# Shared starting credit for the vector engine's "free" semaphores and the matching tensor-engine wait thresholds

A Trainium2 kernel in raw Bass, reviewed for correctness before it was run.

## The reference

~~~python
import math
import jax, jax.numpy as jnp
from jax import lax
import numpy as np
D_MODEL = 2048
BATCH = 1
SEQ = 256
DEPTH = 2
HEAD_DIM = 128
SB_HEADS = D_MODEL // HEAD_DIM
DIL_CONFIGS = ((128, 1), (512, 4), (2048, 16))
N_DIL_GROUPS = len(DIL_CONFIGS)
DIL_HEADS_PER_GROUP = 6
DIL_HEADS = N_DIL_GROUPS * DIL_HEADS_PER_GROUP
D_FF = -(-(8 * D_MODEL) // (3 * 256)) * 256
BLOCK_Q = 128
ROPE_THETA = 10000.0
LN_EPS = 1e-5
DEEPNORM_ALPHA = (2.0 * DEPTH) ** 0.25
DEEPNORM_BETA = (8.0 * DEPTH) ** -0.25
N_SB_LAYERS = (DEPTH + 1) // 2
N_DIL_LAYERS = DEPTH // 2
kernel_name = 'stickbreak_dilated_deepnorm_hybrid'
def layer_norm(x, g, b):
    xf = x.astype(jnp.float32)
    mu = jnp.mean(xf, axis=-1, keepdims=True)
    var = jnp.mean(jnp.square(xf - mu), axis=-1, keepdims=True)
    y = (xf - mu) * lax.rsqrt(var + LN_EPS) * g.astype(jnp.float32) + b.astype(jnp.float32)
    return y.astype(x.dtype)
def rope_tables(seq_len, dim):
    pos = jnp.arange(seq_len, dtype=jnp.float32)
    inv_freq = ROPE_THETA ** (-jnp.arange(0, dim, 2, dtype=jnp.float32) / dim)
    ang = pos[:, None] * inv_freq[None, :]
    return jnp.cos(ang), jnp.sin(ang)
def apply_rope(x, cos, sin):
    xf = x.astype(jnp.float32)
    x1, x2 = jnp.split(xf, 2, axis=-1)
    c = cos[None, :, None, :]
    s = sin[None, :, None, :]
    return jnp.concatenate([x1 * c - x2 * s, x1 * s + x2 * c], axis=-1).astype(x.dtype)
def stick_breaking_attention(q, k, v):
    b, s, h, d = q.shape
    n_blocks = s // BLOCK_Q
    scale = 1.0 / math.sqrt(d)
    kpos = jnp.arange(s)
    def block(i):
        t0 = i * BLOCK_Q
        qb = lax.dynamic_slice_in_dim(q, t0, BLOCK_Q, axis=1)
        z = jnp.einsum('bqhd,bkhd->bhqk', qb, k, preferred_element_type=jnp.float32) * scale
        qpos = t0 + jnp.arange(BLOCK_Q)
        causal = kpos[None, :] < qpos[:, None]
        log_stay = jnp.where(causal, jax.nn.log_sigmoid(-z), 0.0)
        later = lax.cumsum(log_stay, axis=3, reverse=True) - log_stay
        w = jnp.where(causal, jnp.exp(jax.nn.log_sigmoid(z) + later), 0.0)
        o = jnp.einsum('bhqk,bkhd->bqhd', w, v.astype(jnp.float32))
        return o.astype(q.dtype)
    out = lax.map(block, jnp.arange(n_blocks))
    return jnp.moveaxis(out, 0, 1).reshape(b, s, h, d)
def dilated_window_attention(q, k, v, window, dilation):
    b, s, h, d = q.shape
    n_keys = window // dilation + 1
    n_blocks = s // BLOCK_Q
    scale = 1.0 / math.sqrt(d)
    steps = dilation * jnp.arange(n_keys)
    def block(i):
        t0 = i * BLOCK_Q
        qpos = t0 + jnp.arange(BLOCK_Q)
        idx = qpos[:, None] - steps[None, :]
        valid = idx >= 0
        flat = jnp.maximum(idx, 0).reshape(-1)
        kg = jnp.take(k, flat, axis=1).reshape(b, BLOCK_Q, n_keys, h, d)
        vg = jnp.take(v, flat, axis=1).reshape(b, BLOCK_Q, n_keys, h, d)
        qb = lax.dynamic_slice_in_dim(q, t0, BLOCK_Q, axis=1)
        sc = jnp.einsum('bqhd,bqmhd->bhqm', qb, kg, preferred_element_type=jnp.float32) * scale
        sc = jnp.where(valid[None, None], sc, -jnp.inf)
        m = jnp.max(sc, axis=-1, keepdims=True)
        p = jnp.exp(sc - m)
        den = jnp.sum(p, axis=-1)
        o = jnp.einsum('bhqm,bqmhd->bqhd', p, vg.astype(jnp.float32))
        o = o / jnp.transpose(den, (0, 2, 1))[..., None]
        lse = jnp.transpose(m[..., 0] + jnp.log(den), (0, 2, 1))
        return o.astype(q.dtype), lse
    o, lse = lax.map(block, jnp.arange(n_blocks))
    o = jnp.moveaxis(o, 0, 1).reshape(b, s, h, d)
    lse = jnp.moveaxis(lse, 0, 1).reshape(b, s, h)
    return o, lse
def stick_breaking_mixer(x, w_qkv, w_o):
    b, s, _ = x.shape
    qkv = (x @ w_qkv).reshape(b, s, 3, SB_HEADS, HEAD_DIM)
    o = stick_breaking_attention(qkv[:, :, 0], qkv[:, :, 1], qkv[:, :, 2])
    return o.reshape(b, s, SB_HEADS * HEAD_DIM) @ w_o
def dilated_mixer(x, w_qkv, w_o, cos, sin):
    b, s, _ = x.shape
    qkv = (x @ w_qkv).reshape(b, s, 3, N_DIL_GROUPS, DIL_HEADS_PER_GROUP, HEAD_DIM)
    outs, lses = [], []
    for g, (window, dilation) in enumerate(DIL_CONFIGS):
        q = apply_rope(qkv[:, :, 0, g], cos, sin)
        k = apply_rope(qkv[:, :, 1, g], cos, sin)
        o, lse = dilated_window_attention(q, k, qkv[:, :, 2, g], window, dilation)
        outs.append(o)
        lses.append(lse)
    share = jax.nn.softmax(jnp.stack(lses, axis=0), axis=0)
    o = jnp.stack(outs, axis=0) * share[..., None].astype(x.dtype)
    o = jnp.moveaxis(o, 0, 2).reshape(b, s, DIL_HEADS * HEAD_DIM)
    return o @ w_o
def swiglu(x, w_gate_up, w_down):
    gate, up = jnp.split(x @ w_gate_up, 2, axis=-1)
    return (jax.nn.silu(gate) * up) @ w_down
def setup_inputs(seed: int = 0) -> dict:
    key = jax.random.key(seed)
    ks = jax.random.split(key, 12)
    f32 = jnp.float32
    sb_w = SB_HEADS * HEAD_DIM
    dil_w = DIL_HEADS * HEAD_DIM
    sb_col_scale = jnp.concatenate([jnp.ones((2 * sb_w,), f32), jnp.full((sb_w,), DEEPNORM_BETA, f32)])
    dil_col_scale = jnp.concatenate([jnp.ones((2 * dil_w,), f32), jnp.full((dil_w,), DEEPNORM_BETA, f32)])
    x = jax.random.normal(ks[0], (BATCH, SEQ, D_MODEL), f32)
    w_qkv_sb = jax.random.normal(ks[1], (N_SB_LAYERS, D_MODEL, 3 * sb_w), f32) * (D_MODEL ** -0.5) * sb_col_scale
    w_o_sb = jax.random.normal(ks[2], (N_SB_LAYERS, sb_w, D_MODEL), f32) * (sb_w ** -0.5) * DEEPNORM_BETA
    w_qkv_dil = jax.random.normal(ks[3], (N_DIL_LAYERS, D_MODEL, 3 * dil_w), f32) * (D_MODEL ** -0.5) * dil_col_scale
    w_o_dil = jax.random.normal(ks[4], (N_DIL_LAYERS, dil_w, D_MODEL), f32) * (dil_w ** -0.5) * DEEPNORM_BETA
    ln_mix_g = 1.0 + 0.02 * jax.random.normal(ks[5], (DEPTH, D_MODEL), f32)
    ln_mix_b = 0.02 * jax.random.normal(ks[6], (DEPTH, D_MODEL), f32)
    w_gate_up = jax.random.normal(ks[7], (DEPTH, D_MODEL, 2 * D_FF), f32) * (D_MODEL ** -0.5)
    w_down = jax.random.normal(ks[8], (DEPTH, D_FF, D_MODEL), f32) * (D_FF ** -0.5) * DEEPNORM_BETA
    ln_ffn_g = 1.0 + 0.02 * jax.random.normal(ks[9], (DEPTH, D_MODEL), f32)
    ln_ffn_b = 0.02 * jax.random.normal(ks[10], (DEPTH, D_MODEL), f32)
    return {'x': x, 'w_qkv_sb': w_qkv_sb, 'w_o_sb': w_o_sb, 'w_qkv_dil': w_qkv_dil, 'w_o_dil': w_o_dil,
            'ln_mix_g': ln_mix_g, 'ln_mix_b': ln_mix_b, 'w_gate_up': w_gate_up, 'w_down': w_down,
            'ln_ffn_g': ln_ffn_g, 'ln_ffn_b': ln_ffn_b}
def reference(x, w_qkv_sb, w_o_sb, w_qkv_dil, w_o_dil, ln_mix_g, ln_mix_b, w_gate_up, w_down, ln_ffn_g, ln_ffn_b):
    cos, sin = rope_tables(x.shape[1], HEAD_DIM)
    for i in range(DEPTH):
        j = i // 2
        if i % 2 == 0:
            mixed = stick_breaking_mixer(x, w_qkv_sb[j], w_o_sb[j])
        else:
            mixed = dilated_mixer(x, w_qkv_dil[j], w_o_dil[j], cos, sin)
        x = layer_norm(DEEPNORM_ALPHA * x + mixed, ln_mix_g[i], ln_mix_b[i])
        x = layer_norm(DEEPNORM_ALPHA * x + swiglu(x, w_gate_up[i], w_down[i]), ln_ffn_g[i], ln_ffn_b[i])
    return x
_drawn_inputs = setup_inputs
def setup_inputs(seed=0):
    import zlib
    import numpy as np
    out = dict(_drawn_inputs(seed))
    spreads = {}
    factors = {'w_o_dil': 2.834}
    for name, (base, spread) in spreads.items():
        noise = np.random.default_rng([zlib.crc32(name.encode()), seed]).standard_normal(out[name].shape)
        drawn = base * np.exp(spread * noise) if base else spread * noise
        out[name] = __import__('jax').numpy.asarray(drawn.astype(out[name].dtype))
    for name, factor in factors.items():
        out[name] = (out[name] * factor).astype(out[name].dtype)
    return out
~~~

## The kernel before

This version passed the check below.

Parts that the change does not touch are left out, as marked.

~~~python
import math
from contextlib import ExitStack
import numpy as np
import concourse.bass as bass
from concourse import mybir
F32 = mybir.dt.float32
F32R = mybir.dt.float32r
ALU = mybir.AluOpType
ACT = mybir.ActivationFunctionType
AX = mybir.AxisListType
P = 128
SEQ = 256
TT = SEQ // P
D = 2048
KT = D // P
HD = 128
SB_HEADS = D // HD
DIL = ((128, 1), (512, 4), (2048, 16))
G = len(DIL)
HPG = 6
DIL_HEADS = G * HPG
FF = -(-(8 * D) // (3 * 256)) * 256
FKT = FF // P
DEPTH = 2
ALPHA = (2.0 * DEPTH) ** 0.25
EPS = 1e-5
SCALE = 1.0 / math.sqrt(HD)
THETA = 10000.0
COLS = 512
GH = COLS // HD
GROUPS = SB_HEADS // GH
PAIRS = FF // COLS
OUTC = D // COLS
NEG = -1e30
PIECES = TT * OUTC
POOL_PIECES = 2
OUT_ORDER = (2, 0, 3, 4, 1, 5, 6, 7)
SLOTS = 4
class Phase:
    def __init__(self, prev, bodies, cpb, nk, units_per_load, ncols, inc=16, slots=None):
        self.prev, self.bodies, self.cpb, self.nk, self.ncols, self.inc = prev, bodies, cpb, nk, ncols, inc
        self.n = len(nk)
        self.nb = self.n * cpb
        self.k0 = [sum(nk[:u]) for u in range(self.n)]
        self.slot = slots or [u % SLOTS for u in range(self.n)]
# ... lines 46 to 51 left out
        self.fills = [sum(l % SLOTS == s for l in range(self.loads)) for s in range(SLOTS)]
        self.u0 = prev.u0 + prev.bodies * prev.nb if prev else 0
        self.c0 = prev.c0 + prev.bodies * prev.cpb if prev else 0
        self.f0 = [prev.f0[s] + prev.fills[s] * prev.inc * prev.bodies * prev.cpb if prev else 0 for s in range(SLOTS)]
    def unit(self, body, ub):
        return body * self.nb + self.u0 + ub
    def chunk(self, body, ub):
        return body * self.cpb + self.c0 + ub // self.n
# ... lines 60 to 64 left out
    def ring_before(self, body, ub, first):
# ... lines 66 to 70 left out
        if before is None:
            return None
        last = [v for v in range(before.n) if before.slot[v] == self.slot[u]][-1]
        return start - before.n + last + 1
    def raw_before(self, body, cb, l, first):
        start = self.unit(body, cb * self.n)
# ... lines 77 to 79 left out
        if before is None:
            return None
        last = [m for m in range(before.loads) if m % SLOTS == l % SLOTS][-1]
        return start - before.n + before.end_of[last]
TWO8 = [2] * 8
PA = Phase(None, GROUPS, 3, TWO8, [2] * 4, COLS)
PB = Phase(PA, OUTC, 1, TWO8, [2] * 4, COLS)
PC = Phase(PB, PAIRS, 2, TWO8, [2] * 4, COLS)
DOWN_SLOTS = [u % SLOTS for u in range(FKT // 2 - 2)] + [2, 3]
PD = Phase(PC, OUTC, 1, [2] * (FKT // 2), [2] * (FKT // 4), COLS, slots=DOWN_SLOTS)
PE_ = Phase(PD, HPG, 3, TWO8, [2] * 4, G * HD, inc=16 * G)
PF = Phase(PE_, OUTC, 1, [2, 1] * HPG, [2] * HPG, COLS)
PG = Phase(PF, PAIRS, 2, TWO8, [2] * 4, COLS)
PH = Phase(PG, OUTC, 1, [2] * (FKT // 2), [2] * (FKT // 4), COLS, slots=DOWN_SLOTS)
def build(nc, x, w_qkv_sb, w_o_sb, w_qkv_dil, w_o_dil, ln_mix_g, ln_mix_b, w_gate_up, w_down, ln_ffn_g, ln_ffn_b,
          tri, rope, masks, out):
    ctx = ExitStack()
    with ctx:
        def sb(name, shape, dt=F32):
            return ctx.enter_context(nc.sbuf_tensor(name, shape, dt))
        def sem(name):
            return ctx.enter_context(nc.semaphore(name))
# ... lines 102 to 115 left out
        rstd = sb("rstd", [P, TT])
        mx = sb("mx", [P, TT])
        den = sb("den", [P, TT])
        rden = sb("rden", [P, TT])
# ... lines 120 to 149 left out
        TRI = SEQ + P
# ... lines 151 to 155 left out
        GC = G * HD
# ... lines 157 to 161 left out
        SC = G * P + G * SEQ
# ... lines 163 to 170 left out
        bank = [ctx.enter_context(nc.psum_tensor(f"bank{i}", [P, COLS], F32)) for i in range(8)]
        MAIN, UP, TRB, YB = bank[0:2], bank[2:4], bank[4:6], bank[6:8]
        Z = UP
# ... lines 174 to 206 left out
        turned_act = sem("turned_act")
        turned_dve = sem("turned_dve")
        z_done = sem("z_done")
        abs_done = sem("abs_done")
        exp_done = sem("exp_done")
        log_done = sem("log_done")
        stay_done = sem("stay_done")
        stay_masked = sem("stay_masked")
        later_done = sem("later_done")
        w_done = sem("w_done")
        w_masked = sem("w_masked")
        o_done = sem("o_done")
        o_hi_done = sem("o_hi_done")
        o_free = sem("o_free")
        d_free = [sem("d_free0"), sem("d_free1")]
        rope_parts = sem("rope_parts")
        roped = sem("roped")
        d_turned = sem("d_turned")
        d_turned_act = sem("d_turned_act")
        d_turned_dve = sem("d_turned_dve")
        scores_done = sem("scores_done")
        scores_masked = sem("scores_masked")
        max_done = sem("max_done")
        p_done = sem("p_done")
        rden_done = sem("rden_done")
        p_scaled = sem("p_scaled")
        p_turned = sem("p_turned")
        pT_act = sem("pT_act")
        pT_dve = sem("pT_dve")
        do_done = sem("do_done")
        do_hi_done = sem("do_hi_done")
        do_lo_done = sem("do_lo_done")
        silu_done = [sem(f"silu_done{l}") for l in range(DEPTH)]
        h_done = [sem(f"h_done{l}") for l in range(DEPTH)]
        h_turned = [sem(f"h_turned{l}") for l in range(DEPTH)]
        ht_hi_done = [sem(f"ht_hi_done{l}") for l in range(DEPTH)]
        ht_lo_done = [sem(f"ht_lo_done{l}") for l in range(DEPTH)]
        IN_BODY = dict(score=1, mask=3, top=4, exp=5, norm=6, turn=9, take=11, turn2=12, take2=14, pv=15, hi=17, lo=18)
        AT_END = dict(score=1, mask=3, top=3, exp=4, norm=5, turn=6, take=7, turn2=8, take2=9, pv=9, hi=10, lo=10)
        WARM_STATS, WARM_NORM, WARM_SPLIT, WARM_START = 20, 6, 10, 10
        def x_rounds(ev, ub):
            if ev == 0:
                return [ub] if ub < KT // 2 else []
            return [0, 1] if ub == 3 else [ub - 2] if 3 < ub < KT // 2 + 2 else []
        rows_k = "(k p) n -> p k n"
        def gb_col(ln, which, kt):
            return (ln % 2) * 64 + which * 32 + (ln // 2) * KT + kt
        def gb_rows_of(ln):
            gain, bias = (ln_mix_g, ln_mix_b) if ln % 2 == 0 else (ln_ffn_g, ln_ffn_b)
            return gain[ln // 2:ln // 2 + 1, :], bias[ln // 2:ln // 2 + 1, :]
        block = ctx.enter_context(nc.Block())
        @block.sync
        def _(sp):
            def load(ph, body, cb, l, first, source):
                before = ph.raw_before(body, cb, l, first)
                if before is not None:
                    sp.wait_ge(lo_done, before)
                u = ph.first_of[l]
                k0, nk = ph.k0[u], sum(ph.nk[u:ph.end_of[l]])
                dst = raw[:, l % SLOTS, 0:nk * ph.ncols].rearrange("p (k n) -> p k n", k=nk)
                for d, s in source(body, cb, l, k0, nk, dst):
                    sp.dma_start(d, s).then_inc(raw_full[l % SLOTS], 16)
            def walk(ph, source):
                for cb in range(ph.cpb):
                    for l in range(ph.loads):
                        load(ph, 0, cb, l, True, source)
                with sp.Fori(1, ph.bodies) as i:
                    for cb in range(ph.cpb):
                        for l in range(ph.loads):
                            load(ph, i, cb, l, False, source)
            def plain(w, col):
                def source(body, cb, l, k0, nk, dst):
                    rows = w[k0 * P:(k0 + nk) * P, bass.ds(col(body, cb), COLS)]
                    return [(dst, rows.rearrange(rows_k, p=P))]
                return source
            def dilated_qkv(body, cb, l, k0, nk, dst):
                for g in range(G):
                    col = body * HD + (cb * DIL_HEADS + g * HPG) * HD
                    rows = w_qkv_dil[0, k0 * P:(k0 + nk) * P, bass.ds(col, HD)]
                    yield dst[:, :, g * HD:(g + 1) * HD], rows.rearrange(rows_k, p=P)
            def dilated_out(body, cb, l, k0, nk, dst):
                by_head = w_o_dil[0].rearrange("(g h p) n -> h p g n", g=G, h=HPG)
                return [(dst, by_head[l, :, :, bass.ds(body * COLS, COLS)])]
            sp.dma_start(consts[:, :, :], tri).then_inc(consts_in, 16)
# ... lines 291 to 321 left out
        def _(pe):
            def unit(ph, body, ub, a_hi, a_lo, banks, free=None):
                u, w = ub % ph.n, ph.ncols
                pe.wait_ge(lo_done, ph.unit(body, ub) + 1)
                for tt in range(TT):
                    if free is not None:
                        pe.wait_ge(*free[tt])
                    for kk in range(ph.nk[u]):
                        col = slice(kk * w, (kk + 1) * w)
# ... lines 331 to 373 left out
            def sb_later(g, h, z):
# ... lines 375 to 377 left out
                nc.tensor.matmul(z[:, P:SEQ], negones, s_buf[:, h, SEQ:TRI], start=False, stop=True,
                                 skip_group_check=True).then_inc(later_done, 1)
            def sb_values(g, h, o, free=None):
                pe.wait_ge(w_masked, g * GH + h + 1)
                pe.wait_ge(sb_free[0], g * 3 + 3)
                pe.wait_ge(sb_free[1], g * 3 + 3)
                if free is not None:
                    pe.wait_ge(o_free, free)
                cols = slice(h * HD, (h + 1) * HD)
                nc.tensor.matmul(o[:, 0:SEQ], sv[:, 0, cols], ew_buf[:, h, 0:SEQ], start=True, stop=False,
# ... lines 388 to 402 left out
            def sb_body(i, first):
                for ub in range(PA.nb):
                    part = ub // PA.n
                    if first and part == 0:
                        x_before(0, ub)
                    free = None
                    if ub % PA.n == 0 and not (first and part == 0):
                        free = [(sb_free[tt], i * 3 + part) for tt in range(TT)]
                    unit(PA, i, ub, xt_hi, xt_lo, MAIN, free)
                    if first and ub == 9:
                        pe.wait_ge(rows_in, 64)
                        nc.tensor.transpose(YB[1][:, 0:P], gb_rows[:, :], ident).then_inc(gbT_made, 1)
                    if not first:
                        h, step = divmod(ub - 1, 4)
                        if ub >= 1 and step == 0 and h < GH:
                            sb_scores(i - 1, h, Z[h % 2])
                        h, step = divmod(ub - 4, 4)
                        if ub >= 4 and step == 0 and h < GH:
                            sb_later(i - 1, h, Z[h % 2])
                        h, step = divmod(ub - 7, 4)
                        if ub >= 7 and step == 0 and h < GH:
                            sb_values(i - 1, h, YB[h % 2], free=(i - 1) * GH + h + 1)
                    if ub == 17:
                        sb_turn(i, 0, sq)
                    if ub == 20:
                        sb_turn(i, 1, sk)
            pe.wait_ge(consts_in, 16)
            sb_body(0, True)
            with pe.Fori(1, GROUPS) as i:
                sb_body(i, False)
            def y_chunk(ph, ln, c, a_hi, a_lo, first, ub):
                free = None
                if ub == 0 and not first:
                    free = [(y_added, c * 2 + (8 * ln - 1 + tt)) for tt in range(TT)]
                unit(ph, c, ub, a_hi, a_lo, YB, free)
            def y_rest(ph, ln, a_hi, a_lo):
                with pe.Fori(1, OUTC) as c:
                    for ub in range(ph.nb):
                        y_chunk(ph, ln, c, a_hi, a_lo, False, ub)
            last = GROUPS - 1
            pe.wait_ge(o_free, GH * last + 2)
            pe.wait_ge(turned_act, GROUPS * 2)
            pe.wait_ge(turned_dve, GROUPS * 2)
            for h in range(GH):
                sb_scores(last, h, Z4[h])
            for ub in range(PB.nb):
                if ub >= 6:
                    pe.wait_ge(o_free, GH * last + 2 + 2 * (ub - 6) + 2)
                y_chunk(PB, 0, 0, ot_hi, ot_lo, True, ub)
                for h in range(GH):
                    if ub == 3:
                        sb_later(last, h, Z4[h])
                    if ub == 4:
                        sb_values(last, h, MAIN[h // 2][:, (h % 2) * SEQ:(h % 2 + 1) * SEQ])
            y_rest(PB, 0, ot_hi, ot_lo)
            def turn_h(l, c):
                pe.wait_ge(h_done[l], c * 2 + 2)
                pe.wait_ge(ht_lo_done[l], c * 2)
                for r in range(2):
                    for kk in range(2):
                        for tt in range(TT):
                            k = 2 * r + kk
                            t = nc.tensor.transpose(TRB[r][:, (2 * kk + tt) * P:(2 * kk + tt + 1) * P],
                                                    stg[:, tt, k * P:(k + 1) * P], ident)
                    t.then_inc(h_turned[l], 1)
            def pair(ph, l, ev, c, first):
                for ub in range(ph.nb):
                    if first:
                        x_before(ev, ub)
                    banks = (MAIN, UP)[ub // ph.n]
                    free = None
                    if ub % ph.n == 0 and not first:
                        read = (silu_done, h_done)[ub // ph.n][l]
                        free = [(read, c * 2 - 1 + tt) for tt in range(TT)]
                    unit(ph, c, ub, xt_hi, xt_lo, banks, free)
                    if ub == 4 and not first:
                        turn_h(l, c - 1)
            def swiglu(pg, pd, l):
                ev = 2 * l + 1
                pair(pg, l, ev, 0, True)
                with pe.Fori(1, PAIRS) as c:
                    pair(pg, l, ev, c, False)
                for ub in range(pd.nb):
                    if ub == 0:
                        pe.wait_ge(ht_lo_done[l], 2 * (PAIRS - 1))
                    if ub >= pd.nb - 2:
                        pe.wait_ge(ht_lo_done[l], 2 * (PAIRS - 1) + ub - (pd.nb - 2) + 1)
                    y_chunk(pd, 2 * l + 1, 0, arena_hi, arena_lo, True, ub)
                    if ub == 4:
                        turn_h(l, PAIRS - 1)
                y_rest(pd, 2 * l + 1, arena_hi, arena_lo)
            swiglu(PC, PD, 0)
            def d_turn(i, part, src):
                pe.wait_ge(roped, i * 4 + 2 * part + 2)
                if part == 1:
                    pe.wait_ge(d_turned_act, i * 2 + 1)
                    pe.wait_ge(d_turned_dve, i * 2 + 1)
                for g in range(G):
                    for tt in range(TT):
                        at = (g % 2) * SEQ + tt * P
                        t = nc.tensor.transpose(TRB[g // 2][:, at:at + P], src[:, tt, g * HD:(g + 1) * HD], ident)
                    if g >= 1:
                        t.then_inc(d_turned, 1)
            def d_steps(ub, h, pos, second, third):
                if ub == pos["score"]:
                    pe.wait_ge(d_turned_act, h * 2 + 2)
                    pe.wait_ge(d_turned_dve, h * 2 + 2)
                    pe.wait_ge(do_lo_done, h * 2)
                    for g in range(G):
                        nc.tensor.matmul(Z[0][:, g * P:(g + 1) * P], dqT[:, g, 0:P], dkT[:, g, 0:P], start=True,
                                         stop=True)
                    for g in range(2):
                        nc.tensor.matmul(Z[1][:, g * SEQ:(g + 1) * SEQ], dqT[:, g, P:SEQ], dkT[:, g, :], start=True,
                                         stop=True)
                    nc.tensor.matmul(third[:, 0:SEQ], dqT[:, 2, P:SEQ], dkT[:, 2, :], start=True,
                                     stop=True).then_inc(scores_done, 1)
                if ub == pos["turn"]:
                    pe.wait_ge(p_scaled, h * 2 + 2)
                for g in range(G):
                    if ub == pos["turn2" if g == 2 else "turn"]:
                        if g == 2:
                            pe.wait_ge(pT_act, h * 2 + 1)
                        for n, at in enumerate((g * P, G * P + g * SEQ, G * P + g * SEQ + P)):
                            t = nc.tensor.transpose(TRB[g % 2][:, n * P:(n + 1) * P], sm[:, at:at + P], ident)
                        t.then_inc(p_turned, 1)
                if ub == pos["pv"]:
                    pe.wait_ge(pT_act, h * 2 + 2)
                    pe.wait_ge(pT_dve, h + 1)
                    for tt in range(TT):
                        pe.wait_ge(d_free[tt], h * 3 + 3)
                    for g in range(G):
                        dst, at = (second, g * SEQ) if g < 2 else (third, 0)
                        cols = slice(g * HD, (g + 1) * HD)
                        nc.tensor.matmul(dst[:, at:at + SEQ], dv[:, 0, cols], pT[:, g, 0:SEQ], start=True, stop=False,
                                         skip_group_check=True)
                        t = nc.tensor.matmul(dst[:, at + P:at + SEQ], dv[:, 1, cols], pT[:, g, SEQ:TRI], start=False,
                                             stop=True, skip_group_check=True)
                        if g >= 1:
                            t.then_inc(do_done, 1)
            def d_body(i, first):
                for ub in range(PE_.nb):
                    part = ub // PE_.n
                    if first and part == 0:
                        x_before(2, ub)
                    free = None
                    if ub % PE_.n == 0 and not (first and part == 0):
                        free = [(d_free[tt], i * 3 + part) for tt in range(TT)]
                    unit(PE_, i, ub, xt_hi, xt_lo, MAIN, free)
                    if not first:
                        d_steps(ub, i - 1, IN_BODY, YB[1], YB[0])
                    if ub == 17:
                        d_turn(i, 0, dq)
                    if ub == 21:
                        d_turn(i, 1, dk)
            d_body(0, True)
            with pe.Fori(1, HPG) as i:
                d_body(i, False)
            pe.wait_ge(do_lo_done, 2 * (HPG - 1))
            for ub in range(PF.nb):
                if ub == AT_END["hi"]:
                    pe.wait_ge(do_lo_done, 2 * HPG)
                y_chunk(PF, 2, 0, ot_hi, ot_lo, True, ub)
                if ub == AT_END["score"]:
                    for tt in range(TT):
                        pe.wait_ge(d_free[tt], 3 * HPG)
                d_steps(ub, HPG - 1, AT_END, MAIN[0], MAIN[1])
            y_rest(PF, 2, ot_hi, ot_lo)
            swiglu(PG, PH, 1)
        @block.scalar
        def _(act):
            def split(ph, body, ub, first):
                u = ub % ph.n
                l = ph.load[u]
                if u == ph.first_of[l]:
                    act.wait_ge(raw_full[l % SLOTS], ph.filled(body, ub))
                before = ph.ring_before(body, ub, first)
                if before is not None:
                    act.wait_ge(unit_used, before)
                at, n = (ph.k0[u] - ph.k0[ph.first_of[l]]) * ph.ncols, ph.nk[u] * ph.ncols
                nc.scalar.activation(w_hi[:, ph.slot[u], 0:n], raw[:, l % SLOTS, at:at + n], ACT.Copy).then_inc(hi_done, 1)
            def x_round(ev, r):
                act.wait_ge(xt_turned, 8 * ev + r + 1)
                if r >= 2:
                    act.wait_ge(xt_lo_done, 8 * ev + r - 1)
                tmp = stg[:, r % 2, :]
                if ev == 0:
                    nc.scalar.activation(tmp, TRB[r % 2][:, :], ACT.Copy).then_inc(xt_read, 1)
                else:
                    for kk in range(2):
                        g, b = (gb_col(ev - 1, v, 2 * r + kk) for v in range(2))
                        a = nc.scalar.activation(tmp[:, kk * SEQ:(kk + 1) * SEQ], TRB[r % 2][:, kk * SEQ:(kk + 1) * SEQ],
                                                 ACT.Identity, bias=gbT[:, b:b + 1], scale=gbT[:, g:g + 1])
                    a.then_inc(xt_read, 1)
            def x_before(ev, ub):
                for r in x_rounds(ev, ub):
                    x_round(ev, r)
            def stage(tt0_chunk, dst, width, free):
                act.wait_ge(tt0_done, tt0_chunk + 1)
                nc.scalar.activation(dst[:, 0, :], MAIN[0][:, 0:width], ACT.Copy).then_inc(free[0], 1)
            def sb_abs_exp(g, heads, z):
                for h in heads:
# ... lines 604 to 619 left out
            def sb_body(i, first):
                for ub in range(PA.nb):
                    if first:
                        x_before(0, ub)
# ... lines 624 to 655 left out
            def rest(ph):
                with act.Fori(1, ph.bodies) as c:
                    for ub in range(ph.nb):
                        split(ph, c, ub, False)
            last = GROUPS - 1
            for ub in range(PB.nb):
                split(PB, 0, ub, True)
                if ub == 2:
                    stage(PB.c0 - 1, sv, COLS, sb_free)
                    sb_abs_exp(last, range(GH), Z4)
                if ub == 3:
                    sb_log(last, range(GH))
                if ub == 4:
                    for h in range(GH):
                        sb_weights(last, h, Z4[h])
                if ub == 6:
                    sb_out(last, 0, 2, MAIN[0])
                    sb_out(last, 2, 2, MAIN[1])
            rest(PB)
            def ht_hi(l, c):
# ... lines 676 to 680 left out
            def pair(ph, l, ev, c, first):
                for ub in range(ph.nb):
                    if first:
                        x_before(ev, ub)
# ... lines 685 to 687 left out
                    if ub == (10 if first else 9):
# ... lines 689 to 692 left out
                        for tt in range(TT):
# ... lines 694 to 697 left out
                            nc.scalar.activation(stg[:, tt, :], MAIN[tt][:, :], ACT.Silu).then_inc(silu_done[l], 1)
            def swiglu(pg, pd, l):
                ev = 2 * l + 1
                pair(pg, l, ev, 0, True)
                with act.Fori(1, PAIRS) as c:
                    pair(pg, l, ev, c, False)
                for ub in range(pd.nb):
                    split(pd, 0, ub, True)
                    if ub == 6:
                        ht_hi(l, PAIRS - 1)
                rest(pd)
            act.wait_ge(gbT_ready, 1)
            swiglu(PC, PD, 0)
            def d_steps(ub, h, pos, second, third):
                if ub == pos["exp"]:
                    for t, cols in ((0, slice(0, G * P)), (1, slice(G * P, SC))):
                        act.wait_ge(max_done, h * 2 + t + 1)
                        nc.scalar.activation(sm[:, cols], sm[:, cols], ACT.Exp, bias=mx[:, t:t + 1],
                                             accum_out=den[:, t:t + 1]).then_inc(p_done, 1)
                for g in (0, 2):
# ... lines 718 to 727 left out
            def d_body(i, first):
                for ub in range(PE_.nb):
                    if first:
                        x_before(2, ub)
# ... lines 732 to 748 left out
            d_body(0, True)
            with act.Fori(1, HPG) as i:
                d_body(i, False)
            for ub in range(PF.nb):
                split(PF, 0, ub, True)
                if ub == 1:
                    stage(PF.c0 - 1, dv, GC, d_free)
                d_steps(ub, HPG - 1, AT_END, MAIN[0], MAIN[1])
            rest(PF)
            swiglu(PG, PH, 1)
        @block.vector
        def _(dve):
# ... lines 761 to 794 left out
            def x_before(ev, ub):
# ... lines 796 to 800 left out
                for r in x_rounds(ev, ub):
# ... lines 802 to 807 left out
                    if ev > 0 and r in (0, 2):
                        norm(ev - 1, r // 2 + 2)
            def stage(units, dst, width, free):
                dve.wait_ge(unit_used, units)
                nc.vector.tensor_copy(dst[:, 1, :], MAIN[1][:, 0:width]).then_inc(free[1], 1)
            def sb_stay(g, h, z):
                dve.wait_ge(log_done, g * GH + h + 1)
                nc.vector.scalar_tensor_tensor(out=s_buf[:, h, :], in0=z[:, 0:TRI], scalar=0.0,
                                               in1=ew_buf[:, h, :], op0=ALU.max, op1=ALU.add).then_inc(stay_done, 1)
            def sb_out(g, h, n, bank):
                dve.wait_ge(o_hi_done, g * GH + h + n)
                heads = bass.ds(g * GH + h, n)
                nc.vector.tensor_tensor(ot_lo[:, heads, :], bank[:, 0:n * SEQ].rearrange("p (a t) -> p a t", a=n),
                                        ot_hi[:, heads, :].bitcast(F32), ALU.subtract).then_inc(o_free, n)
            def sb_body(i, first):
                for ub in range(PA.nb):
                    if first:
                        x_before(0, ub)
                    split(PA, i, ub)
                    if not first:
                        if ub == 1:
                            stage(PA.unit(i, 0), sv, COLS, sb_free)
                        h, step = divmod(ub - 4, 4)
                        if ub >= 4 and step == 0 and h < GH:
                            sb_stay(i - 1, h, Z[h % 2])
                        h, step = divmod(ub - 10, 4)
                        if ub >= 10 and step == 0 and h < GH:
                            sb_out(i - 1, h, 1, YB[h % 2])
                    if ub == (10 if first else 8):
                        stage(PA.unit(i, PA.n), sq, COLS, sb_free)
                    if ub == 16:
                        stage(PA.unit(i, 2 * PA.n), sk, COLS, sb_free)
                    if ub == 19:
                        dve.wait_ge(turned, i * 4 + 2)
                        nc.vector.tensor_scalar(qT[:, 2:4, :], TRB[1][:, :].rearrange("p (h n) -> p h n", h=2), SCALE, None,
                                                ALU.mult).then_inc(turned_dve, 1)
                    if ub == 22:
                        dve.wait_ge(turned, i * 4 + 4)
                        nc.vector.tensor_copy(kT[:, 2:4, :], TRB[1][:, :].rearrange("p (h n) -> p h n", h=2)).then_inc(
                            turned_dve, 1)
            nc.vector.memset(mx[:, :], 0.0).then_inc(o_free, 2)
            sb_body(0, True)
            with dve.Fori(1, GROUPS) as i:
                sb_body(i, False)
            def y_rest(ph, ln):
                if ln > 0:
                    dve.wait_ge(resid_done, 8 * ln)
                with dve.Fori(1, OUTC) as c:
                    for ub in range(ph.nb):
                        split(ph, c, ub)
                        for tt in range(TT):
                            if ub == 0:
                                y_add(ph, ln, c - 1, tt)
                            if ub == 1:
                                y_stat(ln, c - 1, tt)
            last = GROUPS - 1
            for ub in range(PB.nb):
                split(PB, 0, ub)
                if ub == 2:
                    stage(PB.u0, sv, COLS, sb_free)
                if ub == 3:
                    for h in range(GH):
                        sb_stay(last, h, Z4[h])
                if ub == 6:
                    sb_out(last, 0, 2, MAIN[0])
                    sb_out(last, 2, 2, MAIN[1])
            y_rest(PB, 0)
            def h_take(ph, l, c):
                for tt in range(TT):
                    dve.wait_ge(silu_done[l], c * 2 + tt + 1)
                    if tt == 0:
                        dve.wait_ge(tt0_done, c * 2 + ph.c0 + 2)
                    else:
                        dve.wait_ge(unit_used, ph.unit(c, ph.nb))
                    nc.vector.tensor_tensor(stg[:, tt, :], stg[:, tt, :], UP[tt][:, :], ALU.mult).then_inc(h_done[l], 1)
            def ht_lo(l, c):
                for r in range(2):
                    dve.wait_ge(ht_hi_done[l], c * 2 + r + 1)
                    tiles = bass.ds(c * 4 + 2 * r, 2)
                    nc.vector.tensor_tensor(arena_lo[:, tiles, :], TRB[r][:, :].rearrange("p (k n) -> p k n", k=2),
                                            arena_hi[:, tiles, :].bitcast(F32), ALU.subtract).then_inc(ht_lo_done[l], 1)
            def pair(pd_before, ph, l, ev, c, first):
                for ub in range(ph.nb):
                    if first:
                        if ub == 2:
# ... lines 893 to 895 left out
                    if not first:
                        if ub == 1:
                            h_take(ph, l, c - 1)
                        if ub == 8:
                            ht_lo(l, c - 1)
            def swiglu(before, pg, pd, l):
                ev = 2 * l + 1
                pair(before, pg, l, ev, 0, True)
                dve.wait_ge(resid_done, 8 * ev)
                with dve.Fori(1, PAIRS) as c:
                    pair(before, pg, l, ev, c, False)
                for ub in range(pd.nb):
                    split(pd, 0, ub)
                    if ub == 1:
                        h_take(pg, l, PAIRS - 1)
                    if ub == 7:
                        ht_lo(l, PAIRS - 1)
                y_rest(pd, ev)
            swiglu(PB, PC, PD, 0)
            def rope_half(i, part, tt, dst):
# ... lines 916 to 927 left out
            def d_steps(ub, h, pos, second, third):
# ... lines 929 to 934 left out
                if ub == pos["top"]:
                    dve.wait_ge(scores_masked, h * 3 + 3)
                    for t, cols in ((0, slice(0, G * P)), (1, slice(G * P, SC))):
                        nc.vector.tensor_reduce(mx[:, t:t + 1], sm[:, cols], AX.X, ALU.max, negate=True).then_inc(max_done, 1)
                if ub == pos["norm"]:
                    dve.wait_ge(p_done, h * 2 + 2)
# ... lines 941 to 948 left out
                if ub == pos["lo"]:
                    dve.wait_ge(do_hi_done, h * 2 + 1)
                    two = bass.ds(h * G, 2)
                    nc.vector.tensor_tensor(ot_lo[:, two, :], second[:, :].rearrange("p (k n) -> p k n", k=2),
                                            ot_hi[:, two, :].bitcast(F32), ALU.subtract).then_inc(do_lo_done, 1)
                    dve.wait_ge(do_hi_done, h * 2 + 2)
                    one = bass.ds(h * G + 2, 1)
                    nc.vector.tensor_tensor(ot_lo[:, one, :].rearrange("p a n -> p (a n)"), third[:, 0:SEQ],
                                            ot_hi[:, one, :].rearrange("p a n -> p (a n)").bitcast(F32),
                                            ALU.subtract).then_inc(do_lo_done, 1)
            def d_body(i, first):
                for ub in range(PE_.nb):
                    if first:
                        if ub == 2:
# ... lines 963 to 985 left out
            d_body(0, True)
            with dve.Fori(1, HPG) as i:
                d_body(i, False)
            for ub in range(PF.nb):
                split(PF, 0, ub)
                if ub == 1:
                    stage(PF.u0, dv, GC, d_free)
                d_steps(ub, HPG - 1, AT_END, MAIN[0], MAIN[1])
            y_rest(PF, 2)
            swiglu(PF, PG, PH, 1)
# ... lines 996 to 1021 left out
        def _(pool):
# ... lines 1023 to 1052 left out
            for g in range(GROUPS - 1):
                sb_masks(g, range(GH))
            last = GROUPS - 1
            for h in range(GH):
                causal(s_buf, h, stay_done, GH * last + h + 1, stay_masked)
            for h in range(GH):
                causal(ew_buf, h, w_done, GH * last + h + 1, w_masked)
            inv_sqrt(0)
            residual(0)
# ... lines 1062 to 1099 left out
_INS = ["x", "w_qkv_sb", "w_o_sb", "w_qkv_dil", "w_o_dil", "ln_mix_g", "ln_mix_b", "w_gate_up", "w_down", "ln_ffn_g",
        "ln_ffn_b"]
def kernel(**inputs):
# ... lines 1103 to 1107 left out
    for name, a in [(n, np.ascontiguousarray(inputs[n])) for n in _INS] + [("tri", tri), ("rope", rope), ("masks", masks)]:
        arrays[f"in_{name}"] = a
        args.append(nc.dram_tensor(f"in_{name}", a.shape, mybir.dt.from_np(a.dtype), kind="ExternalInput").ap())
    args.append(nc.dram_tensor("out_0", (1, SEQ, D), F32, kind="ExternalOutput").ap())
# ... lines 1112 to 1115 left out
~~~

## The change

`o_free`, `do_lo_done` and `ht_lo_done`, by which VectorE tells TensorE that attention output banks or transpose banks have been drained, now all start with a credit of `FREE = 2`. A short run of memsets at the head of the vector program posts that credit. Every TensorE threshold on `do_lo_done` and `ht_lo_done` rises by the same amount. In the loops, where the helper is called with the previous trip's index, the thresholds then no longer start at zero and often equal the neighbouring thresholds.

~~~diff
--- before.py
+++ after.py
@@ -240,8 +240,9 @@
         h_done = [sem(f"h_done{l}") for l in range(DEPTH)]
         h_turned = [sem(f"h_turned{l}") for l in range(DEPTH)]
         ht_hi_done = [sem(f"ht_hi_done{l}") for l in range(DEPTH)]
         ht_lo_done = [sem(f"ht_lo_done{l}") for l in range(DEPTH)]
+        FREE = 2
         IN_BODY = dict(score=1, mask=3, top=4, exp=5, norm=6, turn=9, take=11, turn2=12, take2=14, pv=15, hi=17, lo=18)
         AT_END = dict(score=1, mask=3, top=3, exp=4, norm=5, turn=6, take=7, turn2=8, take2=9, pv=9, hi=10, lo=10)
         WARM_STATS, WARM_NORM, WARM_SPLIT, WARM_START = 20, 6, 10, 10
         def x_rounds(ev, ub):
@@ -446,9 +447,9 @@
             for h in range(GH):
                 sb_scores(last, h, Z4[h])
             for ub in range(PB.nb):
                 if ub >= 6:
-                    pe.wait_ge(o_free, GH * last + 2 + 2 * (ub - 6) + 2)
+                    pe.wait_ge(o_free, GH * last + FREE + 2 * (ub - 6) + 2)
                 y_chunk(PB, 0, 0, ot_hi, ot_lo, True, ub)
                 for h in range(GH):
                     if ub == 3:
                         sb_later(last, h, Z4[h])
@@ -456,9 +457,9 @@
                         sb_values(last, h, MAIN[h // 2][:, (h % 2) * SEQ:(h % 2 + 1) * SEQ])
             y_rest(PB, 0, ot_hi, ot_lo)
             def turn_h(l, c):
                 pe.wait_ge(h_done[l], c * 2 + 2)
-                pe.wait_ge(ht_lo_done[l], c * 2)
+                pe.wait_ge(ht_lo_done[l], c * 2 + FREE)
                 for r in range(2):
                     for kk in range(2):
                         for tt in range(TT):
                             k = 2 * r + kk
@@ -483,11 +484,11 @@
                 with pe.Fori(1, PAIRS) as c:
                     pair(pg, l, ev, c, False)
                 for ub in range(pd.nb):
                     if ub == 0:
-                        pe.wait_ge(ht_lo_done[l], 2 * (PAIRS - 1))
+                        pe.wait_ge(ht_lo_done[l], 2 * (PAIRS - 1) + FREE)
                     if ub >= pd.nb - 2:
-                        pe.wait_ge(ht_lo_done[l], 2 * (PAIRS - 1) + ub - (pd.nb - 2) + 1)
+                        pe.wait_ge(ht_lo_done[l], 2 * (PAIRS - 1) + ub - (pd.nb - 2) + 1 + FREE)
                     y_chunk(pd, 2 * l + 1, 0, arena_hi, arena_lo, True, ub)
                     if ub == 4:
                         turn_h(l, PAIRS - 1)
                 y_rest(pd, 2 * l + 1, arena_hi, arena_lo)
@@ -506,9 +507,9 @@
             def d_steps(ub, h, pos, second, third):
                 if ub == pos["score"]:
                     pe.wait_ge(d_turned_act, h * 2 + 2)
                     pe.wait_ge(d_turned_dve, h * 2 + 2)
-                    pe.wait_ge(do_lo_done, h * 2)
+                    pe.wait_ge(do_lo_done, h * 2 + FREE)
                     for g in range(G):
                         nc.tensor.matmul(Z[0][:, g * P:(g + 1) * P], dqT[:, g, 0:P], dkT[:, g, 0:P], start=True,
                                          stop=True)
                     for g in range(2):
@@ -556,12 +557,12 @@
                         d_turn(i, 1, dk)
             d_body(0, True)
             with pe.Fori(1, HPG) as i:
                 d_body(i, False)
-            pe.wait_ge(do_lo_done, 2 * (HPG - 1))
+            pe.wait_ge(do_lo_done, 2 * (HPG - 1) + FREE)
             for ub in range(PF.nb):
                 if ub == AT_END["hi"]:
-                    pe.wait_ge(do_lo_done, 2 * HPG)
+                    pe.wait_ge(do_lo_done, 2 * HPG + FREE)
                 y_chunk(PF, 2, 0, ot_hi, ot_lo, True, ub)
                 if ub == AT_END["score"]:
                     for tt in range(TT):
                         pe.wait_ge(d_free[tt], 3 * HPG)
@@ -844,9 +845,10 @@
                     if ub == 22:
                         dve.wait_ge(turned, i * 4 + 4)
                         nc.vector.tensor_copy(kT[:, 2:4, :], TRB[1][:, :].rearrange("p (h n) -> p h n", h=2)).then_inc(
                             turned_dve, 1)
-            nc.vector.memset(mx[:, :], 0.0).then_inc(o_free, 2)
+            for free in (o_free, do_lo_done, *ht_lo_done):
+                nc.vector.memset(mx[:, :], 0.0).then_inc(free, FREE)
             sb_body(0, True)
             with dve.Fori(1, GROUPS) as i:
                 sb_body(i, False)
             def y_rest(ph, ln):
~~~

## The check

The check is the build for the chip, then a run in the instruction-level simulator with its race detector on. The run must end, and the outputs must be finite and agree with the reference within bounds. The ways it can end:

A. it passes
B. a data race: two accesses to the same memory (SBUF, PSUM or DRAM) that nothing orders, a PSUM bank conflict among them
C. a semaphore race: a wait that different increments can meet, or an increment or clear that is not ordered with a wait and can change what the wait sees
D. deadlock or hang: instructions wait on each other for ever, whether the build finds the cycle, the simulator stops, or the run times out
E. NaN or inf turns up in an output or on the way
F. wrong values: finite, but they differ from the reference by more than the check allows
G. a read of memory that was never written or still holds another tile's data, or an access out of bounds
H. the build refuses the kernel: no space, an operand or instruction that the hardware rules do not allow, or a check of the builder such as low-precision accumulation
I. the chip stops the program with an error

## The review, before the run

**What changes.** Only thresholds and starting credits move; no data instruction inside a phase does. Three questions matter: does each wait demand the same real event as before, can the credit arrive late or twice, and are the new memsets themselves clean?

**`ht_lo_done[l]`.** VectorE posts 1 per `r`, so 2 per pair. With the credit, the count after `n` pairs is 2n + 2.
- `turn_h(l, c)` waits `c * 2 + FREE`. For c = 0 that is 2, met by the memset alone. For c = 1 it is 4, which needs both subtractions of pair 0. `TRB` cannot be overwritten early.
- In the loop, `turn_h(l, c - 1)` waits 2c for both `h_done` and `ht_lo_done`, and each is reachable.
- In the down phase, `ub == 0` waits 2·10 + 2 = 22 (`PAIRS` is 11), which is ten pairs plus credit. `turn_h(l, 10)` at `ub == 4` also waits 22.
- The last two units wait 23 and 24. The total posted is 2 + 22 = 24, so both are reachable and exact.
- Both layers have their own semaphore, and `*ht_lo_done` credits each once.

**`do_lo_done`.** VectorE posts 2 per head.
- Scores of head h wait 2h + 2: head 0 needs only the credit, and head 5 needs 12, which is five heads plus credit.
- Before the output phase the wait is 2·5 + 2 = 12. At `AT_END["hi"]` it is 14, and the total is 2 + 12 = 14. Program order agrees: `lo` is posted at `ub` 10 on VectorE without needing PE's `ub` 10 unit.

**`o_free`.** `FREE` replaces a literal 2. The untouched wait `GH * last + 2` and the `free=(i - 1) * GH + h + 1` waits keep their meaning, because that credit was already 2. The last-group thresholds 12 + 2 + 2 = 16 and 18 match the two `sb_out(..., 2, ...)` increments.

**Missed waits.** Every visible wait on the two newly credited counters carries the offset. A remaining unshifted wait would pass one pair or head early. The visible ScalarE and Pool code does not consume them; ScalarE's part of this handshake posts `ht_hi_done` and `do_hi_done`.

**Deadlock.** The memsets are the first instructions of the vector program shown before `sb_body(0, True)` and have no wait, so each credit is posted before any consumer needs it. No new cycle appears.

**Semaphore order.** All increments of each counter come from VectorE instructions in one in-order queue. A wait for the credit value cannot be met by a later data increment in place of the memset.

**The memsets: the least trusted place.** `for free in (o_free, do_lo_done, *ht_lo_done)` issues four memsets of the same `mx[:, :]` with no wait between them. This is a same-engine write after write.
- The kernel carefully waits on VectorE's own counter for a read after write, for instance `scores_masked` before `tensor_reduce`. That matches the Trainium skill's VectorE page, which measures stale data for that pattern only.
- Here nothing reads `mx` between the writes, all four store 0.0, and the queue is strict FIFO.
- The first real writer, `tensor_reduce(mx[:, t:t + 1], ...)`, comes after PE has waited on `do_lo_done` and posted `scores_done`. ScalarE reads `mx` only after `max_done`.
- The fourth memset's own counter, `ht_lo_done[1]`, is first waited on after the dilated layer. Its order with that reduce rests on engine order, or on later VectorE increments that PE has already observed.
- If the detector demands a semaphore for any same-engine overlap, this would be reported at once. TensorE's unsynchronised accumulating writes to one bank show that in-order writes are accepted there.

**Other matters.** Shapes, dtypes, PSUM placement and numerics are unchanged. `FREE` is defined in `build` before the engine closures use it.

Chances: A 60, B 34, C 2, D 1, E 0.5, F 1, G 0.5, H 1, I 0.

Forecast: A

## The result

The version failed with a data race.

~~~text
RaceCondition: Single-core race (core 0)
WRITE(mx) without proper synchronization with prior op WRITE(mx) which is DVE instruction #1, but this WRITE is only synchronized with DVE instructions through #0.
Prior Instruction I-7438 : DVE Memset out=[dt.float32@mx_set:[[2, 128], [1, 2]]] mode=Const constant=0  update:S[o_free]+=2
Current Instruction I-7439 : DVE Memset out=[dt.float32@mx_set:[[2, 128], [1, 2]]] mode=Const constant=0  update:S[do_lo_done]+=2
~~~

## The repair

A later version passed the same check. Against the failing version:

~~~diff
--- before.py
+++ after.py
@@ -435,19 +435,19 @@
                 free = None
                 if ub == 0 and not first:
                     free = [(y_added, c * 2 + (8 * ln - 1 + tt)) for tt in range(TT)]
                 unit(ph, c, ub, a_hi, a_lo, YB, free)
             def y_rest(ph, ln, a_hi, a_lo):
                 with pe.Fori(1, OUTC) as c:
                     for ub in range(ph.nb):
                         y_chunk(ph, ln, c, a_hi, a_lo, False, ub)
             last = GROUPS - 1
-            pe.wait_ge(o_free, GH * last + 2)
+            pe.wait_ge(o_free, GH * last + FREE)
             pe.wait_ge(turned_act, GROUPS * 2)
             pe.wait_ge(turned_dve, GROUPS * 2)
             for h in range(GH):
                 sb_scores(last, h, Z4[h])
             for ub in range(PB.nb):
                 if ub >= 6:
                     pe.wait_ge(o_free, GH * last + FREE + 2 * (ub - 6) + 2)
                 y_chunk(PB, 0, 0, ot_hi, ot_lo, True, ub)
                 for h in range(GH):
@@ -840,20 +840,20 @@
                         stage(PA.unit(i, 2 * PA.n), sk, COLS, sb_free)
                     if ub == 19:
                         dve.wait_ge(turned, i * 4 + 2)
                         nc.vector.tensor_scalar(qT[:, 2:4, :], TRB[1][:, :].rearrange("p (h n) -> p h n", h=2), SCALE, None,
                                                 ALU.mult).then_inc(turned_dve, 1)
                     if ub == 22:
                         dve.wait_ge(turned, i * 4 + 4)
                         nc.vector.tensor_copy(kT[:, 2:4, :], TRB[1][:, :].rearrange("p (h n) -> p h n", h=2)).then_inc(
                             turned_dve, 1)
-            for free in (o_free, do_lo_done, *ht_lo_done):
-                nc.vector.memset(mx[:, :], 0.0).then_inc(free, FREE)
+            for free, small in ((o_free, mx), (do_lo_done, rden), (ht_lo_done[0], veps), (ht_lo_done[1], mv[:, 0, :])):
+                nc.vector.memset(small[:, :], 0.0).then_inc(free, FREE)
             sb_body(0, True)
             with dve.Fori(1, GROUPS) as i:
                 sb_body(i, False)
             def y_rest(ph, ln):
                 if ln > 0:
                     dve.wait_ge(resid_done, 8 * ln)
                 with dve.Fori(1, OUTC) as c:
                     for ub in range(ph.nb):
                         split(ph, c, ub)
~~~

## Which parts matter

Each of these was run through the same check:

- only the part of the repair at lines 444 to 444 (from `pe.wait_ge(o_free, GH * last + 2)`) of the failing version: failed with a data race, as before
- only the part of the repair at lines 849 to 850 (from `for free in (o_free, do_lo_done, *ht_lo_done):`) of the failing version: passed the check

## Why

**The fault.** These two lines cause it:

`for free in (o_free, do_lo_done, *ht_lo_done):`
`nc.vector.memset(mx[:, :], 0.0).then_inc(free, FREE)`

`DEPTH` is 2, so `ht_lo_done` holds two semaphores and the loop unrolls to four VectorE memsets. All four write the whole of `mx`. Each posts to a different semaphore, and no `dve.wait_ge` stands between them.

**How the message comes about.**
- The first memset is the prior instruction, `DVE Memset out=[dt.float32@mx_set:[[2, 128], [1, 2]]]` with `update:S[o_free]+=2`. The tool numbers it DVE instruction #1.
- The second memset writes the same access pattern and carries `update:S[do_lo_done]+=2`.
- The detector needs the second write to be ordered after the completion of #1. It finds the write "only synchronized with DVE instructions through #0". Read plainly, no completed VectorE instruction has been observed at that point.
- Program order in VectorE's queue does not count as that ordering here. The overlap is therefore a write after write on `mx` that nothing orders.

The report stops at the first pair. By the code, the third and fourth memsets repeat the pattern, but no message shows them.

The earlier version had a single memset of `mx`, posting 2 to `o_free`, so there was no second memset for it to collide with. The change needed three more credits and took them from copies of that instruction, destination included.

**The repair.** The loop now pairs each semaphore with its own target: `o_free` with `mx`, `do_lo_done` with `rden`, `ht_lo_done[0]` with `veps` and `ht_lo_done[1]` with `mv[:, 0, :]`. The four writes no longer share bytes, so they need no order among themselves. This removes the conflicting accesses, so it is a cure and does not merely quiet the report. Run alone, this part passed.

The other hunk rewrites `pe.wait_ge(o_free, GH * last + 2)` with `FREE`. `FREE` is 2, so the threshold is unchanged. Run alone, it failed with a data race as before. It has nothing to do with the fault.

**What else the runs show.** The repaired version keeps the raised thresholds on `ht_lo_done` and `do_lo_done`, and those on `o_free`, whose values the change left as they were, and it passes. The credit arithmetic was therefore not the problem.

**What is not settled.**
- The declarations of `veps` and `mv`, and the later uses of `veps`, `mv` and `rden`, are in lines left out. That their later writes are ordered after these memsets rests on the passing run.
- Keeping `mx` for all four and waiting on the previous credit before each memset, for instance `dve.wait_ge(o_free, FREE)` before the second, should also order the writes. Not run.
- A single memset that posts one credit, with the other counters left without an offset, also avoids the overlap. That is the arrangement of the version before the change, which passed.

## On a chip

Probably no harm on a chip in this instance: all four memsets store 0.0 to the same bytes and the printed code reads `mx` only much later, so either order leaves the same contents; this rests on the code. The Trainium skill's VectorE page measures stale reads between two unwaited Vector instructions but gives no measurement of a write after write, so overlapping writes of different values would not be covered by this argument.

## The review in hindsight

The review picked out the right place, calling the four memsets "The memsets: the least trusted place", and it described the same-engine write after write exactly. It then chose A, with B at 34.

The step that went wrong is "TensorE's unsynchronised accumulating writes to one bank show that in-order writes are accepted there." It assumed, without checking, that an allowance seen for accumulating matmuls in PSUM carries over to VectorE writes in SBUF. It also leaned on "the queue is strict FIFO" and "all four store 0.0". Issue order is not completion, and the report shows this detector going by accesses and ordering, since both writes it names store 0.

The code offered a closer comparison. Where the printed vector code issues back-to-back writes to one small tensor, as in `tensor_reduce(mx[:, t:t + 1], ...)`, each trip takes its own column. No printed VectorE pair rewrites the same bytes with no wait between, so nothing printed of the passing version showed that such a pair is accepted.

The threshold counts were right: the repaired version keeps those raised thresholds and passes.

## What to carry to other kernels

When an instruction that exists only to post a semaphore is duplicated, check its destination as well as its counts: here two VectorE memsets of one tensor with no wait between them were reported as a race although both wrote 0.0. VectorE's queue order was not accepted as ordering for these overlapping writes. Giving each instruction its own destination passed here, but the other users of a borrowed destination still have to be checked for order. Do not carry over from TensorE's accumulating writes what the detector will allow on VectorE.
